# A change to a kernel

A Trainium2 kernel in raw Bass. Each change is traced through the code before it is run; then its result is given, and at the end why.

## The inputs

From the reference program:

~~~python
D_MODEL = 1024
BATCH = 1
SEQ = 512
DEPTH = 1
MIX_WIDTH = D_MODEL
CONV_WIDTH = MIX_WIDTH // 2
CONV_GROUPS = 8
CONV_K = 3
RET_WIDTH = MIX_WIDTH - CONV_WIDTH
RET_HEADS = 4
RET_HEAD_DIM = RET_WIDTH // RET_HEADS
RET_CHUNK = 128
ROPE_BASE = 10000.0
D_FF = 4 * D_MODEL
NORM_EPS = 1e-6
IN_COLS = 3 * CONV_WIDTH + 4 * RET_WIDTH
HEAD_DIM = 64
N_FOX_HEADS = 8
N_DSA_HEADS = 8
N_IDX_HEADS = 4
IDX_DIM = 64
TOPK_MAX = 256
Q_BLOCK = 128
N_BUCKETS = 32
MAX_DISTANCE = 128
D_FF_2 = 4 * D_MODEL
EPS = 1e-6
FOX_W = N_FOX_HEADS * HEAD_DIM
DSA_W = N_DSA_HEADS * HEAD_DIM
SPLIT_SIZES = [
    FOX_W, FOX_W, FOX_W,
    N_FOX_HEADS,
    DSA_W, DSA_W, DSA_W,
    N_IDX_HEADS * IDX_DIM,
    IDX_DIM,
    N_IDX_HEADS,
    D_MODEL, D_MODEL,
]
D_IN = int(sum(SPLIT_SIZES))
SPLIT_POINTS = [int(v) for v in np.cumsum(SPLIT_SIZES)[:-1]]
_drawn_inputs = setup_inputs
def setup_inputs(seed=0):
    out = dict(first_inputs(seed))
    for name, value in second_inputs(seed + 1).items():
        if name != "x":
            out[name + "_2"] = value
    return out
def setup_inputs(seed=0):
    import zlib
    import numpy as np
    out = dict(_drawn_inputs(seed))
    spreads = {}
    factors = {'ret_norm_g': 2.887,
     'g_norm1_2': 5.156,
     'b_forget_2': 7.234,
     'g_norm2_2': 3.928,
     'g_final_2': 2.906}
    for name, (base, spread) in spreads.items():
        noise = np.random.default_rng([zlib.crc32(name.encode()), seed]).standard_normal(out[name].shape)
        drawn = base * np.exp(spread * noise) if base else spread * noise
        out[name] = __import__('jax').numpy.asarray(drawn.astype(out[name].dtype))
    for name, factor in factors.items():
        out[name] = (out[name] * factor).astype(out[name].dtype)
    return out
~~~

## The kernel

This version passes the check below. Parts that the changes do not touch are left out, as marked.

~~~python
from contextlib import ExitStack
import concourse.bass as bass
import numpy as np
from concourse import mybir
F32 = mybir.dt.float32
F32R = mybir.dt.float32r
BF16 = mybir.dt.bfloat16
ALU = mybir.AluOpType
ACT = mybir.ActivationFunctionType
P = 128
T = 512
NT = T // P
D = 1024
KC = D // P
QW = D // 2
NQ = QW // P
DFF = 4 * D
NF = DFF // D
HEADS = 8
HD = 64
# ... lines 21 to 25 left out
BUCKETS = 32
NREL = T + P
MASKED = -3.0e38
TAKEN = -3.4e38
SA, SB, TR, OU = 4, 5, 6, 7
# ... lines 31 to 41 left out
VAT = {}
# ... lines 43 to 46 left out
NVEC = _n
# ... lines 48 to 56 left out
TAT = {}
_n = 0
for _name, _cols in TABS:
    TAT[_name] = _n
    _n += _cols
NTAB = _n
SMALL = TAT["onehot"]
# ... lines 64 to 98 left out
    def __init__(self, before, n, k, dmas=()):
# ... lines 100 to 105 left out
    def turn(self, s, i):
        return self.base[s] + i
    def landed(self, s, i):
        return self.raws[s] + 16 * self.dmas[s] * (i + 1)
def build(nc, tab, x, norm1_g, w_in, conv_w, conv_norm_g, ret_norm_g, w_out, norm2_g, w_up, w_down,
# ... lines 111 to 121 left out
    st_idx = Stage(st_mlp, 1, 3, [1, 1, 3])
# ... lines 123 to 131 left out
    bias_rows = nc.dram_tensor("bias_rows", [HEADS, P, NREL], F32).ap()
# ... lines 133 to 135 left out
    with ctx:
        def sb(name, shape, dt=F32, where=ctx):
            return where.enter_context(nc.sbuf_tensor(name, shape, dt))
        sems = {}
        def sem(name):
            if name not in sems:
                sems[name] = ctx.enter_context(nc.semaphore(name))
            return sems[name]
# ... lines 144 to 150 left out
        scores.close()
# ... lines 152 to 154 left out
        small = sb("small", [P, SMALL])
        ident = small[:, TAT["ident"]:TAT["ident"] + P]
        group64 = small[:, TAT["group64"]:TAT["group64"] + P]
        identb, causalb = sb("identb", [P, P], BF16), sb("causalb", [P, P], BF16)
        ones = sb("ones", [P, P])
        ones_r, group_r = sb("ones_r", [P, P], F32R), sb("group_r", [P, P], F32R)
        epsc, spare = sb("epsc", [P, 1]), sb("spare", [P, 1])
        vec = sb("vec", [P, NVEC])
# ... lines 163 to 166 left out
        bfor = sb("bfor", [HEADS, 1])
# ... lines 168 to 170 left out
        odd = ExitStack()
        probt_odd = sb("probt_odd", [P, TURNED], where=odd)
        prob_evens = sb("prob_evens", [P, 2, KEYROW], where=odd)
        odd.close()
        nt = sb("nt", [P, 3, T])
        nsq = sb("nsq", [P, 2, T])
        nrs = sb("nrs", [P, T])
# ... lines 178 to 186 stand in the diff
        start.close()
        acc = sb("acc", [P, 6 * D], where=one)
        mix = ExitStack()
        rope = sb("rope", [P, 2, T], where=mix)
        cosr, sinr = rope[:, 0, :], rope[:, 1, :]
        ccs = sb("ccs", [P, T], where=mix)
# ... lines 193 to 200 stand in the diff
        turned_done = ExitStack()
        sq_hi = sb("sq_hi", [P, T], F32R, where=turned_done)
        sb("sg_kept", [P, T], where=turned_done)
        sq_lo = sb("sq_lo", [P, T], F32R, where=turned_done)
        turned_done.close()
        osb, sg, silu = sb("osb", [P, T], where=mix), sb("sg", [P, T], where=mix), sb("silu", [P, T], where=mix)
        prod, ycv = sb("prod", [P, T + 2], where=mix), sb("ycv", [P, T], where=mix)
        r1 = sb("r1", [P, T], where=mix)
        r1sq = qf
# ... lines 210 to 215 stand in the diff
        vtoks = sb("vtoks", [P, 2, NT, QW], where=merge)
        q_up, q_dn = sb("q_up", [P, 4, T], F32R, where=merge), sb("q_dn", [P, 4, T], F32R, where=merge)
        merge.close()
        m_hi, m_lo = sb("m_hi", [P, KC, T], F32R, where=two), sb("m_lo", [P, KC, T], F32R, where=two)
        keys_done = ExitStack()
        gates = sb("gates", [P, 4, T], where=keys_done)
        keys_done.close()
        merged = ExitStack()
# ... lines 224 to 226 left out
        merged.close()
# ... lines 228 to 230 left out
        index = ExitStack()
        qi, ki = sb("qi", [P, 2, T], where=index), sb("ki", [P, T], where=index)
        fw = sb("fw", [P, T], where=index)
        index.close()
# ... lines 235 to 237 left out
        two.close()
        last = ExitStack()
        xrow = sb("xrow", [P, NT, D], where=last)
        otok = sb("otok", [P, NT, D], where=last)
        last.close()
        ps = ctx.enter_context(nc.psum_tensor("ps", [P, 8, T], F32))
# ... lines 244 to 247 left out
        bank_free = [sem(f"bank_free{s}") for s in range(SLOTS)]
        def turned(dst, i):
            return bass.AP(dst[:].tensor, dst[:].offset + i * P, [dst[:].ap[0], [KEYROW, i + 1], [1, P]])
# ... lines 251 to 254 left out
        def _(sp):
# ... lines 256 to 267 left out
                             x[0].rearrange("(i p) c -> p i c", p=P)[:, :, c * D // NT:(c + 1) * D // NT]
                             ).then_inc(sem(f"x_in{c}"), 16)
# ... lines 270 to 287 stand in the diff
                             ).then_inc(done, 16)
            x_load(0)
# ... lines 290 to 294 left out
            for name, n in VECS[1:]:
# ... lines 296 to 299 left out
                    src = src.rearrange("a (j p) -> (a j) p", p=P)
                else:
# ... lines 302 to 319 stand in the diff
            def ada_load(q, d, i, b):
                sp.wait_ge(sem(f"ada_used{b}"), q * 4 + 2 * d + i + 1)
# ... lines 322 to 335 stand in the diff
                        load(st_mlp, s, q * 4 + i, (whole, cols(w_up, q * D + i * 4 * P + s * P)))
                        if s == 0:
                            ada_load(q, 0, i, 1)
                        if s == 2:
                            ada_load(q, i, 1 - i, 0)
                for i in range(2):
                    for s in range(4):
                        src = w_down.rearrange("(q k p) n -> q p k n", q=NF, p=P)[
                            ds(q, 1), :, :, ds(i * 4 * P + s * P, P)].rearrange("q p k n -> p (q k) n")
                        load(st_mlp, s, q * 4 + 2 + i, (whole, src))
                        if s == 0:
# ... lines 347 to 355 stand in the diff
            load(st_idx, 1, 0, (whole, cols(w_in_2, W2_QI + P)))
            load(st_idx, 2, 0, (lambda d: d[:, :, 0:HD], cols(w_in_2, W2_KI, HD)),
                 (lambda d: d[:, :, HD:HD + HEADS], cols(w_in_2, W2_F, HEADS)),
                 (lambda d: d[:, :, HD + 32:HD + 32 + IDX_HEADS], cols(w_in_2, W2_WI, IDX_HEADS)))
# ... lines 360 to 365 left out
                load(st_att, 0, g, (whole, cols(w_in_2, at_q + g % NQ * P)))
                load(st_att, 1, g, (whole, cols(w_in_2, at_k + g % NQ * P)))
# ... lines 368 to 373 stand in the diff
                else:
                    src = bass.AP(bias_rows.tensor, P - 1 + 2 * (p - NQ) * P * NREL,
                                  [[NREL - 1, P], [P * NREL, 2], [1, T]])
                sp.dma_start(dst, src).then_inc(sem("tab_in"), 16)
            value_loads(0, W2_FV)
# ... lines 379 to 385 stand in the diff
            sp.wait_ge(sem("ada_ready"), 3)
            sp.dma_start(gate_vec.rearrange("(m p) -> p m", p=P), ada[:, 5 * KC:6 * KC], allow_slow_non_contiguous=True
# ... lines 388 to 398 left out
            with sp.Fori(0, KC // 4) as i:
# ... lines 400 to 403 left out
            for dst, src in ((gate_row, gate_vec), (gfin_row, g_final_2)):
                sp.dma_start(dst[:], bass.AP(src.tensor, src.offset, [[0, P], [1, D]])).then_inc(sem("rows_in"), 16)
            with sp.Fori(0, NF) as q:
                with sp.Fori(0, 2) as i:
                    for s in range(4):
                        load(st_mlp2, s, q * 4 + i, (whole, cols(w_mlp1_2, q * D + i * 4 * P + s * P)))
                with sp.Fori(0, 2) as r:
                    for s in range(4):
                        src = w_mlp2_2.rearrange("(q k p) n -> q p k n", q=NF, p=P)[
# ... lines 413 to 423 left out
        def _(pool):
            for s in range(1, SLOTS):
                pool.sem_inc(lo_ready[s], 1)
            pool.memset(ones[:], 1.0).then_inc(sem("const"), 1)
# ... lines 428 to 452 left out
        def _(pe):
            def unit(st, s, i, r_hi, r_lo, chunk_ready=None, part=(0, KC), cols=P, ks=range(KC), bank=None,
                     opens=True, closes=True):
# ... lines 456 to 468 left out
                if closes:
                    last.then_inc(used[s], 1)
            def square_sum(name, between=None):
                pe.wait_ge(sem("total"), sums_before(name) + KC)
                pe.matmul(ps[:, SA, :], ones[:], nt[:, 2, :], start=True, stop=False)
                if between:
                    between()
# ... lines 476 to 490 stand in the diff
                    last = pe.matmul(ps[:, TR, 2 * i:2 * i + 2], nsq[:, (KC - 1) % 2, i * P:(i + 1) * P], gones[:],
                                     start=False, stop=(i == NT - 1))
                last.then_inc(sem("norm_sum"), 1)
            def roots_turned(half):
                bank, src, done = ((SA, nrs, "norm_rinv"), (3, nsq[:, 0, :], "rinv_f"))[half]
                for i in range(NT):
                    t = slice(i * P, (i + 1) * P)
                    pe.wait_ge(sem("roots_spread"), NT * (1 + half) + i + 1)
                    last = pe.transpose(ps[:, bank, t], src[:, t], ident)
                last.then_inc(sem(done), 1)
            def two_units(st, i, r_hi, r_lo, chunk_ready, ks=range(KC), part=(0, KC), lag=0):
                for step in range(part[0], part[1] + lag):
                    for s in range(2):
                        n = step - lag * s
                        if part[0] <= n < part[1]:
                            unit(st, s, i, r_hi, r_lo, chunk_ready if s == 0 else None, part=(n, n + 1), ks=ks,
                                 opens=(n == 0), closes=(n == KC - 1))
            for s in range(SLOTS):
                pe.sem_inc(used[s], 1)
            def turn_in(i, m):
                return pe.transpose(ps[:, SA + m % 4, i * P:(i + 1) * P], xtok[:, i, m * P:(m + 1) * P], ident)
            pe.wait_ge(sem("const"), 1)
            for _ in range(9):
                pe.matmul(ps[:, NT - 1, 0:P], ones[:], ones[:], start=True, stop=True)
            pe.wait_ge(sem("gain_in"), 32)
            pe.transpose(ps[:, KC - 1, 0:KC], vrow[0:KC, :], ident[0:KC, 0:KC]).then_inc(sem("gain_turned"), 1)
            def turn_chunks(c):
                pe.wait_ge(sem(f"x_in{c}"), 16)
                for m in (2 * c, 2 * c + 1):
# ... lines 520 to 523 left out
                    for i in range(NT):
                        last = turn_in(i, m)
# ... lines 526 to 536 stand in the diff
                    t = slice(b * P, (b + 1) * P)
                    last = pe.matmul(ps[:, SA, t], kf[:, t], qf[:, t], start=True, stop=True)
                last.then_inc(sem("ret_s"), 1)
                for b in range(NT - 1):
                    last = pe.transpose(ps[:, SB, b * P:(b + 1) * P], kf[:, b * P:(b + 1) * P], ident)
                last.then_inc(sem("ret_s"), 1)
            def ret_states(p):
# ... lines 544 to 546 left out
                for b in range(NT - 1):
                    last = pe.matmul(ps[:, TR, b * P:(b + 1) * P], ktok[:, b * P:(b + 1) * P], vtok[:, b, ds(p * P, P)],
                                     start=True, stop=True)
                last.then_inc(sem("ret_o"), 1)
            def ret_out(p):
                pe.wait_ge(sem("sdec_ready"), NT * p + NT)
                for i in range(NT):
                    t = slice(i * P, (i + 1) * P)
                    last = pe.matmul(ps[:, OU, t], sdec[:, t], vtok[:, i, ds(p * P, P)], start=True, stop=(i == 0))
                    if i > 0:
                        last = pe.matmul(ps[:, OU, t], qf[:, t], state[:, i - 1, :], start=False, stop=True)
                last.then_inc(sem("ret_o"), 1)
            def unit_and_out(st, j, p):
                unit(st, 0, j, u_hi, u_lo, part=(0, 3), closes=False)
                ret_states(p)
                unit(st, 0, j, u_hi, u_lo, part=(3, KC - 1), opens=False, closes=False)
# ... lines 563 to 614 left out
            unit(st_ret, 0, 0, u_hi, u_lo, part=(0, 2), closes=False)
            pe.wait_ge(sem("x_ready"), KC)
            pe.wait_ge(sem("roots_spread"), NT)
            for i in range(NT):
# ... lines 619 to 628 stand in the diff
                ret(j, j - 1)
            def conv_sum(p):
                pe.wait_ge(sem("csq_ready"), p + 1)
                if p == NQ - 1:
                    pe.matmul(ps[:, SB, :], group64, nsq[:, 1, :], start=True, stop=True
# ... lines 634 to 636 left out
                pe.matmul(ps[:, SB, :], group_r[:], sq_hi[:], start=True, stop=False)
                pe.matmul(ps[:, SB, :], group_r[:], sq_lo[:], start=False, stop=True).then_inc(sem("conv_sum"), 1)
# ... lines 639 to 641 left out
            for j, cut in ((1, 5), (2, 3), (3, 0)):
                unit(st_conv, 0, j, u_hi, u_lo)
                unit(st_conv, 1, j, u_hi, u_lo)
                if cut:
                    unit(st_conv, 2, j, u_hi, u_lo, part=(0, cut), closes=False)
# ... lines 647 to 687 left out
            with pe.Fori(0, 2) as i:
                mlp_down(st_mlp, "mlp", 0, i)
            mlp_parts(st_mlp, "mlp", "n2", 1, NF - 1)
            with pe.Fori(0, 2) as i:
                mlp_up(st_mlp, "n2", NF - 1, i)
            mlp_down(st_mlp, "mlp", NF - 1, 0)
            def ada_rows(n, at, opens=True, closes=True):
                for g in range(4):
                    j = 4 * n + g
                    last = pe.matmul(ps[32 * g:32 * g + 32, SB, :], pick[:, 32 - at:64 - at], acc[:, j * QW:(j + 1) * QW],
                                     start=opens, stop=closes)
                if closes:
                    last.then_inc(sem("ada_sum"), 1)
            def ada_turned(half):
                pe.wait_ge(sem("arow_ready"), half + 1)
                for b in range(4):
                    last = pe.transpose(ps[:, (OU, SB)[half], b * P:(b + 1) * P], adaw[:, half, b * P:(b + 1) * P], ident)
# ... lines 705 to 707 left out
            ada_rows(0, 0)
            for s in range(4):
                unit(st_mlp, s, NF * 4 - 1, y_hi, y_lo)
# ... lines 711 to 720 stand in the diff
                for k in range(KC):
                    c = slice(k * P, (k + 1) * P)
# ... lines 723 to 733 left out
                    pe.matmul(ps[:, OU, :], w_hi[:, 2, c], u_hi[:, k, :], start=(k == 0), stop=False)
# ... lines 735 to 740 left out
                for k in range(KC):
                    pe.matmul(ps[:, OU, :], w_hi[:, 2, k * P:(k + 1) * P], u_lo[:, k, :], start=False, stop=False)
                pe.wait_ge(lo_ready[2], st.turn(2, 0) + 1)
                for k in range(KC):
                    last = pe.matmul(ps[:, OU, :], w_lo[:, 2, k * P:(k + 1) * P], u_hi[:, k, :], start=False, stop=(k == KC - 1))
# ... lines 746 to 770 left out
            def idx_scores(n):
# ... lines 772 to 777 left out
                pe.matmul(ps[:, SA + n % 2, 0:(i + 1) * P], qi[b:b + HD, h // 2, i * P:(i + 1) * P],
                          ki[b:b + HD, 0:(i + 1) * P], start=True, stop=True).then_inc(sem("idx_s"), 1)
# ... lines 780 to 803 left out
            def pv(p, i):
# ... lines 805 to 808 left out
                for j in range(i + 1):
                    for hh in range(2):
                        b = HD * hh
                        at = j * KEYROW + i * P
                        last = pe.matmul(ps[b:b + HD, OU, i * P:(i + 1) * P],
                                         vtoks[:, p // NQ, j, p % NQ * P + b:p % NQ * P + b + HD],
                                         probts[hh][:, at:at + P], start=(j == 0), stop=(j == i))
                last.then_inc(sem("att_o"), 1)
            def pairs(st, s, i):
                def one(k0):
                    return lambda: unit(st, s, i, u_hi, u_lo, part=(k0, k0 + 2), opens=(k0 == 0), closes=(k0 + 2 == KC))
                return [one(k0) for k0 in range(0, KC, 2)]
            def value_slot(r, s, between=None):
# ... lines 822 to 832 left out
                if s < SLOTS - 1:
                    for kk in range(2):
# ... lines 835 to 840 stand in the diff
                        if between:
                            between()
                else:
                    for i in range(NT):
                        block(0, i)
                        block(1, i).then_inc((sem("values"), used[s])[i == NT - 1], 1)
                        if between and i == 1:
                            between()
            n = 0
            def two_scores():
                nonlocal n
                for _ in range(2):
# ... lines 853 to 862 left out
            for _ in range(KC + LOOK - 2):
# ... lines 864 to 1001 left out
        def _(act):
            def cast(st, s, i):
# ... lines 1004 to 1008 left out
                act.activation(w_hi[:, s, :], raw[:, s, :], ACT.Copy).then_inc(hi_ready[s], 1)
# ... lines 1010 to 1022 left out
            def row_copy(n, bank, i, c):
                act.wait_ge(sem("x_turned"), KC + n + 1)
                act.activation(xrow[:, i, c * QW:(c + 1) * QW], ps[:, bank, :], ACT.Copy).then_inc(sem("xrow_ready"), 1)
            def ada_row_copy(half):
                act.wait_ge(sem("ada_sum"), 2 * half + 1)
                act.activation(adaw[:, half, 0:QW], ps[:, SB, :], ACT.Copy).then_inc(sem("arow_ready"), 1)
            def norm(name, shift):
                if name == "n3":
                    act.wait_ge(sem("both_sums"), 2)
                    act.activation(rinv[:, 0:NT], mneg[:, 0:NT], ACT.Sqrt).then_inc(sem("norm_root"), 1)
                    act.wait_ge(sem("both_sums"), 3)
                    act.activation(rinv[:, NT:2 * NT], mneg[:, NT:2 * NT], ACT.Sqrt).then_inc(sem("norm_root"), 1)
                    act.wait_ge(sem("both_sums"), 5)
                    act.wait_ge(sem("const"), 2)
                    for i in range(NT):
                        act.activation(nsq[:, 0, i * P:(i + 1) * P], ones[:], ACT.Copy, scale=rinv[:, NT + i:NT + i + 1]
                                       ).then_inc(sem("roots_spread"), 1)
                else:
                    row_copy(0, SB, 0, 0)
                    act.wait_ge(sem("norm_sum"), NORMS.index(name))
                    act.activation(nrs[:], ps[:, SA, :], ACT.Sqrt, bias=epsc[:, 0:1], scale=1.0 / D
                                   ).then_inc(sem("norm_root"), 1)
                    for m in range(KC):
                        if m == 0:
                            row_copy(1, TR, 1, 0)
                        act.wait_ge(sem("norm_t"), KC * SHIFTED.index(name) + m + 1)
                        act.activation(u_hi[:, m, :], xg[:, m, :], ACT.Copy).then_inc(sem("norm_hi"), 1)
                        if 2 <= m <= 4:
                            row_copy(m, (OU, 2, 3)[m - 2], (2, 0, 1)[m - 2], (0, 1, 1)[m - 2])
                    return
                for m in range(KC):
                    act.wait_ge(sem("norm_t"), KC * SHIFTED.index(name) + m + 1)
                    act.activation(u_hi[:, m, :], nt[:, m % 3, :], ACT.Identity,
# ... lines 1056 to 1061 stand in the diff
            act.dma_start(vrow[0:KC, :], norm1_g.rearrange("(j p) -> j p", p=P)).then_inc(sem("gain_in"), 16)
            act.dma_start(small[:, P:SMALL], tab[:, P:SMALL]).then_inc(sem("small_in"), 16)
            act.wait_ge(sem("const"), 2)
            fetch_sqrt()
            def first_half(half):
                c = slice(half * QW, (half + 1) * QW)
                act.wait_ge(*((sem("w_first"), 16) if half == 0 else (raw_ready[0], 16)))
                act.activation(w_hi[:, 0, c], raw[:, 0, c], ACT.Copy).then_inc(hi_ready[0], 1)
            def value_evac(st, r, i0=0, i1=NT):
                for i in range(i0, i1):
# ... lines 1072 to 1075 left out
                    if st is st_rv:
                        act.activation(vtok[:, i, :], ps[:, i, :], ACT.Copy, scale=rootc[:, i:i + 1]).then_inc(bank_free[i], 1)
                    else:
                        act.activation(vtoks[:, r - 1, i, :], ps[:, i, :], ACT.Copy).then_inc(bank_free[i], 1)
            first_half(0)
            act.wait_ge(sem("gain_ready"), 1)
            for m in range(KC):
                act.wait_ge(sem("x_turned"), m + 1)
                act.activation(u_hi[:, m, :], ps[:, SA + m % 4, :], ACT.Copy,
                               scale=vec[:, VAT["norm1_g"] + m:VAT["norm1_g"] + m + 1]).then_inc(sem("norm_hi"), 1)
# ... lines 1086 to 1097 left out
            act.activation(rootc[:], rootc[:], ACT.Sqrt, bias=epsc[:, 0:1], scale=1.0 / D
# ... lines 1099 to 1101 left out
            value_evac(st_rv, 0, 0, 2)
            cast(st_ret, 2, 0)
# ... lines 1104 to 1114 stand in the diff
                act.activation(ktok[:], ps[:, SB, 0:KEYROW], ACT.Copy, scale=onward[:, ds(p, 1)]
                               ).then_inc(sem("ktok_ready"), 1)
            def osq(p):
                act.wait_ge(sem("ret_o"), 2 * p + 2)
                for i in range(NT):
                    t = slice(i * P, (i + 1) * P)
                    act.activation(nsq[:, 0, t], ps[:, OU, t], ACT.Square, scale=outward[:, ds(p, 1)], accum_out=rowsum[:, i:i + 1]
                                   ).then_inc(sem("ret_sq"), 1)
            def ret_root(p):
                act.wait_ge(sem("ret_sq"), NT * p + NT)
                act.activation(rinv[:, 0:NT], rowsum[:, 0:NT], ACT.Sqrt, bias=epsc[:, 0:1], scale=1.0 / P
                               ).then_inc(sem("ret_root"), 1)
            def ret_hi(p):
                act.wait_ge(sem("ret_y"), p + 1)
                act.activation(y_hi[:, ds(NQ + p, 1), :], nt[:, 1:2, :], ACT.Copy).then_inc(sem("ret_hi"), 1)
# ... lines 1130 to 1157 left out
            def conv_hi(p):
                act.wait_ge(sem("conv_t"), p + 1)
                act.activation(y_hi[:, ds(p, 1), :], nt[:, 0:1, :], ACT.Copy).then_inc(sem("conv_hi"), 1)
# ... lines 1161 to 1178 left out
            for i in range(KC // 4):
                for s in range(4):
# ... lines 1181 to 1184 left out
                    act.wait_ge(sem("vec_ready"), 1)
                    act.activation(u_hi[:, ds(i * 4 + s, 1), :], xres[:, ds(i * 4 + s, 1), :], ACT.Copy,
                                   scale=vec[:, ds(VAT["norm2_g"] + i * 4 + s, 1)]).then_inc(sem("norm_hi"), 1)
                    square("n2", i * 4 + s, "x_mixed", 0, s)
            def mlp(st, name, next_norm):
# ... lines 1190 to 1234 left out
                def sum_rounded(s):
                    if s == 1:
                        act.activation(sq_hi[:], nt[:, 2, :], ACT.Copy).then_inc(sem("sum_hi"), 1)
# ... lines 1238 to 1268 left out
            act.activation(rfin[:], ps[:, 3, :], ACT.Copy).then_inc(sem("root_f"), 1)
            for s in range(2):
                ahead(st_idx, s + 1, 0)
            for s in range(2):
                act.wait_ge(used[s], st_idx.turn(s, 0) + 1)
                act.activation(qi[:, s, P:T], ps[:, s, P:T], ACT.Copy).then_inc(bank_free[s], 1)
            act.wait_ge(used[2], st_idx.turn(2, 0) + 1)
            act.activation(fw[0:HD, :], ps[HD:P, OU, :], ACT.Copy).then_inc(sem("fw_ready"), 1)
            act.activation(ki[0:HD, :], ps[0:HD, OU, :], ACT.Copy).then_inc(sem("ki_ready"), 1)
            act.activation(ki[HD:P, :], ps[0:HD, OU, :], ACT.Copy).then_inc(sem("ki_ready"), 1)
# ... lines 1279 to 1281 left out
            for s in range(3):
                act.wait_ge(bank_free[s], st_idx.turn(s, 0) + 1)
                act.sem_inc(sem("qi_ready"), 1)
            act.wait_ge(sem("fgate_abs"), 1)
            act.activation(nt[0:HEADS, 1, :], nt[0:HEADS, 1, :], ACT.Exp, scale=-1.0).then_inc(sem("fgate_act"), 1)
# ... lines 1287 to 1289 left out
            def relu(n):
                i = n // IDX_HEADS + 1
                act.wait_ge(sem("idx_s"), n + 1)
                act.activation(ps[:, SA + n % 2, 0:(i + 1) * P], ps[:, SA + n % 2, 0:(i + 1) * P], ACT.Relu,
                               scale=HD ** -0.5).then_inc(sem("relu_ready"), 1)
            def q_hi(g, dup):
                at = 2 * (g % 2)
                if not dup:
                    act.wait_ge(used[0], st_att.turn(0, g) + 1)
                    act.activation(q_up[0:HD, at, :], ps[0:HD, 0, :], ACT.Copy).then_inc(sem("q_hi"), 1)
                    act.activation(q_up[HD:P, at + 1, :], ps[HD:P, 0, :], ACT.Copy).then_inc(sem("q_hi"), 1)
                else:
                    act.activation(q_up[HD:P, at, :], ps[0:HD, 0, :], ACT.Copy).then_inc(sem("q_hi"), 1)
                    act.activation(q_up[0:HD, at + 1, :], ps[HD:P, 0, :], ACT.Copy).then_inc(sem("q_hi"), 1)
            def k_hi(g):
                at = 2 * (g % 2)
                act.wait_ge(used[1], st_att.turn(1, g) + 1)
                act.activation(k_both[0:HD, at, :], ps[0:HD, 1, :], ACT.Copy).then_inc(sem("k_hi"), 1)
                act.activation(k_both[HD:P, at + 1, :], ps[HD:P, 1, :], ACT.Copy).then_inc(sem("k_hi"), 1)
            def exps(p, n):
                act.wait_ge(sem("att_logit"), 8 * p + n + 1)
                act.activation(prob(n), prob(n), ACT.Exp, bias=mneg[:, n:n + 1], scale=-1.0,
                               accum_out=rowsum[:, n:n + 1]).then_inc(sem("att_exp"), 1)
            def turned_last(p):
                act.wait_ge(sem("att_t"), 8 * p + 7)
                wait(act, sem("att_o"), NT * p)
                act.activation(turned(probt_even, NT - 1), ps[:, TURNS[0], :].rearrange("p (j t) -> p j t", t=P), ACT.Copy
                               ).then_inc(sem("probt_ready0"), 1)
            def turned_odd(p, i):
# ... lines 1319 to 1321 left out
                act.activation(turned(probt_odd, i), ps[:, TURNS[1], 0:keys].rearrange("p (j t) -> p j t", t=P), ACT.Copy
                               ).then_inc(sem("probt_ready1"), 1)
# ... lines 1324 to 1339 stand in the diff
            value_evac(st_val, 1, 2, NT)
            ahead(st_val, 0, 1)
            ahead(st_val, 1, 1)
            act.wait_ge(sem("forget_ready"), 1)
# ... lines 1344 to 1350 stand in the diff
            k_hi(0)
            ahead(st_att, 1, 0)
# ... lines 1353 to 1359 left out
            def gate_copy(s):
                act.wait_ge(used[s], st_bra.turn(s, 0) + 1)
                act.activation(gates[:, s, :], ps[:, s, :], ACT.Copy).then_inc(bank_free[s], 1)
# ... lines 1363 to 1371 left out
            def m_round(m):
                act.wait_ge(sem("merged"), m + 1)
                act.activation(m_hi[:, m, :], nt[:, 2, :], ACT.Copy).then_inc(sem("m_hi"), 1)
# ... lines 1375 to 1479 left out
        def _(dve):
# ... lines 1481 to 1496 left out
            def norm(name, gain, shift):
                if name == "n3":
                    dve.wait_ge(sem("norm_sum"), NORMS.index(name))
                    f, g = ps[:, TR, 0:2 * NT:2], ps[:, TR, 1:2 * NT:2]
                    dve.tensor_scalar(mneg[:, 0:NT], f, EPS / D, EPS * EPS, ALU.mult, ALU.add
                                      ).then_inc(sem("both_sums"), 1)
                    dve.wait_ge(sem("both_sums"), 1)
                    dve.scalar_tensor_tensor(mneg[:, 0:NT], g, 1.0 / D, mneg[:, 0:NT], ALU.mult, ALU.add
                                             ).then_inc(sem("both_sums"), 1)
                    dve.tensor_scalar(mneg[:, NT:2 * NT], f, 1.0 / D, EPS, ALU.mult, ALU.add
                                      ).then_inc(sem("both_sums"), 1)
                    for half in range(2):
                        c = slice(half * NT, (half + 1) * NT)
                        dve.wait_ge(sem("norm_root"), ROOTED.index(name) + 1 + half)
                        dve.reciprocal(rinv[:, c], rinv[:, c]).then_inc(sem("both_sums"), 1)
                        if half:
                            break
                        dve.wait_ge(sem("both_sums"), 4)
# ... lines 1515 to 1549 left out
            dve.tensor_copy(identb[:], ident).then_inc(sem("masks"), 1)
            dve.memset(prod[:, 0:2], 0.0).then_inc(sem("masks"), 1)
            dve.wait_ge(sem("gain_turned"), 1)
            dve.tensor_copy(vec[:, 0:KC], ps[:, KC - 1, 0:KC]).then_inc(sem("gain_ready"), 1)
# ... lines 1554 to 1562 left out
            dve.tensor_copy(causalb[:], small[:, TAT["causal"]:TAT["causal"] + P]).then_inc(sem("masks"), 1)
            dve.wait_ge(sem("const"), 1)
            dve.tensor_copy(ones_r[:], ones[:]).then_inc(sem("masks"), 1)
# ... lines 1566 to 1578 left out
            dve.wait_ge(sem("vec_ready"), 1)
# ... lines 1580 to 1597 left out
            def ret_states(p):
                dve.wait_ge(sem("ret_o"), 2 * p + 1)
                dve.tensor_copy(state[:, 0, :], ps[:, TR, 0:P]).then_inc(sem("sdec_ready"), 1)
                for b in range(1, NT - 1):
                    dve.wait_ge(sem("sdec_ready"), NT * p + b + 1)
                    dve.scalar_tensor_tensor(state[:, b, :], state[:, b - 1, :], apart[:, ds(p, 1)],
                                             ps[:, TR, b * P:(b + 1) * P], ALU.mult, ALU.add).then_inc(sem("sdec_ready"), 1)
# ... lines 1605 to 1713 left out
            def ada_piece(q, d, i, b):
# ... lines 1715 to 1718 left out
                c = vec[:, ds(VAT["c_2"] + 2 * q + d, 1)]
# ... lines 1720 to 1725 left out
            def wout(st, scale, done, next_norm, gained=False):
                clear_total(next_norm)
                for i in range(KC // 4):
                    for s in range(4):
                        m = i * 4 + s
                        add(st, i, s, m, m, scale(m), done)
# ... lines 1732 to 1735 left out
                                              ).then_inc(sem("gained"), 1)
                        if i * 4 + s < KC - 1:
# ... lines 1738 to 1744 stand in the diff
            dve.tensor_tensor(nt[:, 2, :], nt[:, 2, :], nsq[:, (KC - 1) % 2, :], ALU.add).then_inc(sem("sum_full"), 1)
            def modulation(half):
# ... lines 1747 to 1749 left out
                turned_ada = ps[:, (OU, SB)[half], :].rearrange("p (b g r) -> p g b r", b=4, g=4)
                for n in range(1 + half):
                    c = slice(a + 16 * n, a + 16 * (n + 1))
                    dve.tensor_tensor(ada[:, c].rearrange("p (g b) -> p g b", g=4), turned_ada[:, :, :, n],
                                      vec[:, VAT["b_ada_2"]:VAT["b_ada_2"] + 6 * KC][:, c].rearrange("p (g b) -> p g b", g=4),
# ... lines 1755 to 1757 left out
                dve.scalar_tensor_tensor(gain[:], ada[:, at:at + KC], 1.0, vec[:, g_at:g_at + KC],
                                         ALU.add, ALU.mult).then_inc(sem("gains"), 1)
                if half == 0:
                    dve.wait_ge(sem("gains"), 1)
                    dve.tensor_tensor(gain1[:], gain1[:], vec[:, VAT["final_norm_g"]:VAT["final_norm_g"] + KC],
# ... lines 1763 to 1819 left out
            def mlp_rows():
# ... lines 1821 to 1869 left out
                for s in range(SLOTS):
                    dve.wait_ge(raw_ready[s], st.landed(s, NF * 4 - 1))
# ... lines 1872 to 1893 left out
                def last_front():
                    dve.wait_ge(used[1], st.turn(1, NF * 4 - 1) + 1)
# ... lines 1896 to 1898 left out
                def last_quarter(h):
                    if h == 0:
                        dve.wait_ge(sem("values"), q * 2 * (NT - 1) + (VALUES + NT - 1 + NT))
                    else:
                        dve.wait_ge(used[SLOTS - 1], st.turn(SLOTS - 1, NF * 4 - 1) + 1)
# ... lines 1904 to 1925 left out
            dve.tensor_tensor(gsq[:], vec[:, VAT["final_norm_g"]:VAT["final_norm_g"] + KC],
                              vec[:, VAT["final_norm_g"]:VAT["final_norm_g"] + KC], ALU.mult).then_inc(sem("squares"), 1)
            dve.wait_ge(sem("squares"), 2)
            dve.tensor_copy(gones[:, 0:1], ones[:, 0:1]).then_inc(sem("squares"), 1)
# ... lines 1930 to 1945 left out
            dve.memset(q_dn[0:HD, 1:4:2, :].bitcast(F32), 0.0).then_inc(sem("q_ready"), 1)
# ... lines 1947 to 1949 left out
            dve.tensor_scalar(nt[0:HEADS, 1, :], f, bfor[:, 0:1], None, ALU.add).then_inc(sem("fgate_log"), 1)
            dve.tensor_scalar(nt[0:HEADS, 2, :], f, bfor[:, 0:1], 0.0, ALU.add, ALU.min).then_inc(sem("fgate_log"), 1)
# ... lines 1952 to 1954 left out
            dve.memset(nrs[0:HEADS, :], 1.0).then_inc(sem("fgate_abs"), 1)
# ... lines 1956 to 2006 left out
            def logits(p, n):
# ... lines 2008 to 2012 left out
                if p < NQ:
                    tab = tab2[:, 2 * (p % 2) + n % 2, 0:keys]
                else:
                    tab = tab2[:, 2 * (p % 2) + n % 2, T - keys:T]
# ... lines 2017 to 2135 left out
~~~

## The check

Each version is built for the chip and then run in the instruction-level simulator with its race detector on. The run must end, and the outputs must be finite and agree with the reference within bounds. A version can fail by a data race, a semaphore race, a deadlock, NaN or inf, wrong values, a read of memory that it has not written, or a refusal by the build. The simulator fills memory that was never written with NaN and refuses most reads of bytes that still belong to an earlier tile.

## Change 1, to the kernel above

~~~diff
--- before.py
+++ after.py
@@ -178,9 +178,6 @@
         one = ExitStack()
         fades = sb("fades", [P, P + 4 * NQ], where=one)
         keep, within, onward, apart, outward = [fades[:, 0:P]] + [fades[:, P + n * NQ:P + (n + 1) * NQ] for n in range(4)]
-        rows_made = ExitStack()
-        fbrow = sb("fbrow", [HEADS, NREL], where=rows_made)
-        rows_made.close()
         start = ExitStack()
         xtok = sb("xtok", [P, NT, D], where=start)
         vtok = sb("vtok", [P, NT, QW], where=start)
@@ -193,8 +190,6 @@
         qf, kf = sb("qf", [P, T], where=mix), sb("kf", [P, T], where=mix)
         pre = ExitStack()
         vrow = sb("vrow", [NVEC, P], where=pre)
-        oneh = sb("oneh", [BUCKETS, NREL], where=pre)
-        rbias = sb("rbias", [BUCKETS, HEADS], where=pre)
         pre.close()
         sdec = sb("sdec", [P, T], where=mix)
         ktok, state = sb("ktok", [P, KEYROW], where=mix), sb("state", [P, NT - 1, P], where=mix)
@@ -210,6 +205,10 @@
         mix.close()
         adaw = sb("adaw", [P, 2, 6 * D // 4], where=one)
         gones, pick = sb("gones", [P, 2], where=one), sb("pick", [P, 64], where=one)
+        fbrow = sb("fbrow", [HEADS, NREL], where=one)
+        sb("squares_kept", [P, 3 * T + P], where=one)
+        oneh = sb("oneh", [BUCKETS, NREL], where=one)
+        rbias = sb("rbias", [BUCKETS, HEADS], where=one)
         one.close()
         two = ExitStack()
         merge = ExitStack()
@@ -270,18 +269,6 @@
             def ret_loads(j):
                 for s, at in enumerate([W1_RQ, W1_RK, W1_RG]):
                     load(st_ret, s, j, (whole, cols(w_in, at + j * P)))
-            def brow_copy():
-                sp.wait_ge(sem("brow_read"), 2)
-                sp.dma_start(bias_rows[:, 0:1, :],
-                             bass.AP(fbrow[:].tensor, fbrow[:].offset, [fbrow[:].ap[0], [0, 1], [1, NREL]])
-                             ).then_inc(sem("brow_out"), 16)
-            def brow_spread(j):
-                if j == 0:
-                    sp.wait_ge(sem("brow_out"), 16)
-                h = 2 * j * P * NREL
-                sp.dma_start(bass.AP(bias_rows.tensor, h + NREL, [[P * NREL, 2], [NREL, P - 1], [1, NREL]]),
-                             bass.AP(bias_rows.tensor, h, [[P * NREL, 2], [0, P - 1], [1, NREL]])
-                             ).then_inc(sem("brow_out"), 16)
             def value_rows(s, k0, k1, done):
                 sp.dma_start(raw[:, s, k0 * QW:k1 * QW].rearrange("p (k m) -> p k m", m=QW),
                              w_in.rearrange("(k p) n -> p k n", p=P)[:, 2 * s + k0:2 * s + k1, W1_RV:W1_RV + QW]
@@ -302,18 +289,14 @@
                     src = src.rearrange("(j p) -> j p", p=P)
                 sp.dma_start(vrow[VAT[name]:VAT[name] + n, :], src
                               ).then_inc(sem("vrow_in"), 16)
-            sp.dma_start(oneh[:], tab[0:BUCKETS, TAT["onehot"]:TAT["onehot"] + NREL]).then_inc(sem("bias_in"), 16)
-            sp.dma_start(rbias[:], rel_bias_2).then_inc(sem("bias_in"), 16)
             sp.dma_start(bfor[:], b_forget_2.rearrange("(h a) -> h a", a=1)).then_inc(sem("rope_in"), 16)
             sp.dma_start(rope[:], tab[:, TAT["cos"]:TAT["cos"] + 2 * T].rearrange("p (a t) -> p a t", a=2)
                           ).then_inc(sem("rope_in"), 16)
             ret_loads(0)
             sp.dma_start(fades[:], tab[:, TAT["keep"]:TAT["keep"] + P + 4 * NQ]).then_inc(sem("decay_in"), 16)
             ret_loads(1)
-            brow_copy()
             with sp.Fori(2, NQ) as j:
                 ret_loads(j)
-            brow_spread(0)
             with sp.Fori(0, NQ) as j:
                 for s, at in enumerate([W1_CC, W1_CH, W1_CB]):
                     load(st_conv, s, j, (whole, cols(w_in, at + j * P)))
@@ -322,14 +305,15 @@
                 src = w_ada_2.rearrange("(q k p) n -> q k p n", q=NF, p=P)[
                     ds(q, 1), d, :, ds(i * 3 * D + b * 3 * D // 2, 3 * D // 2)]
                 sp.dma_start(adaw[:, b, :], src.rearrange("q p n -> p (q n)")).then_inc(sem(f"ada_in{b}"), 16)
-            brow_spread(1)
             for i in range(KC // 4):
                 for s in range(4):
                     load(st_out, s, i, (whole, cols(w_out, i * 4 * P + s * P)))
                     if i == 1 and s == 2:
                         sp.wait_ge(sem("mix_done"), 1)
                         ada_load(0, 0, 0, 0)
-            brow_spread(2)
+                        sp.dma_start(oneh[:], tab[0:BUCKETS, TAT["onehot"]:TAT["onehot"] + NREL]
+                                     ).then_inc(sem("bias_in"), 16)
+                        sp.dma_start(rbias[:], rel_bias_2).then_inc(sem("bias_in"), 16)
             def quarter(q, last=False):
                 for i in range(2):
                     for s in range(4):
@@ -347,9 +331,7 @@
                             ada_load(q, 1, i, 1)
                         if s == 2 and not (last and i == 1):
                             ada_load(q + i, 1 - i, 1 - i, 0)
-            quarter(0)
-            brow_spread(3)
-            with sp.Fori(1, NF - 1) as q:
+            with sp.Fori(0, NF - 1) as q:
                 quarter(q)
             quarter(NF - 1, True)
             load(st_idx, 0, 0, (whole, cols(w_in_2, W2_QI)))
@@ -368,6 +350,8 @@
             def tab_load(p):
                 if p >= 2:
                     sp.wait_ge(sem("att_logit"), 8 * (p - 1))
+                if p == NQ:
+                    sp.wait_ge(sem("brow_out"), 16 * (NQ + 1))
                 dst = tab2[:, 2 * (p % 2):2 * (p % 2) + 2, :]
                 if p < NQ:
                     src = bass.AP(forget_rows.tensor, 2 * p * T, [[0, P], [T, 2], [1, T]])
@@ -379,7 +363,6 @@
             value_loads(1, W2_DV)
             att_loads(0)
             sp.wait_ge(sem("ada_sum"), 4)
-            sp.wait_ge(sem("brow_out"), 16 * (NQ + 1))
             sp.wait_ge(sem("forget_out"), 16)
             tab_load(0)
             tab_load(1)
@@ -476,15 +459,14 @@
                 pe.wait_ge(sem("norm_sq"), sums_before(name) + KC)
                 pe.matmul(ps[:, SA, :], ones[:], nsq[:, (KC - 1) % 2, :], start=False, stop=True
                           ).then_inc(sem("norm_sum"), 1)
-            def both_sums():
+            def both_sums(between):
                 pe.wait_ge(sem("total_f"), KC)
                 pe.wait_ge(sem("total"), sums_before("n3") + KC)
                 for i in range(NT):
                     t = slice(i * P, (i + 1) * P)
                     pe.matmul(ps[:, TR, 2 * i:2 * i + 1], nt[:, 1, t], ones[:, 0:1], start=(i == 0), stop=False)
                     pe.matmul(ps[:, TR, 2 * i + 1:2 * i + 2], nt[:, 2, t], ones[:, 0:1], start=False, stop=False)
-                for _ in range(2):
-                    pe.matmul(ps[:, SB, 0:2 * P], ones[:], small[:, 0:2 * P], start=True, stop=True)
+                between()
                 pe.wait_ge(sem("norm_sq"), sums_before("n3") + KC)
                 pe.wait_ge(sem("squares"), 4)
                 for i in range(NT):
@@ -526,11 +508,13 @@
                     last.then_inc(sem("x_turned"), 1)
             def bias_rows_made():
                 pe.wait_ge(sem("bias_in"), 32)
-                pe.matmul(ps[0:HEADS, SB, :], rbias[:], oneh[:, 0:T], start=True, stop=True)
-                pe.matmul(ps[0:HEADS, OU, 0:P], rbias[:], oneh[:, T:NREL], start=True, stop=True
+                pe.wait_ge(bank_free[2], st_idx.turn(2, 0))
+                pe.matmul(ps[0:HEADS, 2, :], rbias[:], oneh[:, 0:T], start=True, stop=True)
+                pe.matmul(ps[0:HEADS, TR, 2 * P:3 * P], rbias[:], oneh[:, T:NREL], start=True, stop=True
                           ).then_inc(sem("brow_done"), 1)
+            def vectors_turned():
                 pe.wait_ge(sem("vrow_in"), 16 * (len(VECS) - 1))
-                pe.transpose(ps[:, OU, P:P + NVEC], vrow[:], ident[0:NVEC, 0:NVEC]).then_inc(sem("brow_done"), 1)
+                pe.transpose(ps[:, OU, 0:NVEC], vrow[:], ident[0:NVEC, 0:NVEC]).then_inc(sem("vec_turned"), 1)
             def ret_scores(p):
                 pe.wait_ge(sem("qk_ready"), 2 * p + 2)
                 for b in range(NT):
@@ -619,10 +603,9 @@
                 last = pe.transpose(ps[:, SA, i * P:(i + 1) * P], osb[:, i * P:(i + 1) * P], ident)
             last.then_inc(sem("gain_turned"), 1)
             unit(st_ret, 0, 0, u_hi, u_lo, part=(2, KC), opens=False)
-            bias_rows_made()
+            vectors_turned()
             unit(st_ret, 1, 0, u_hi, u_lo)
             unit(st_ret, 2, 0, u_hi, u_lo)
-            pe.wait_ge(sem("brow_read"), 2)
             pe.wait_ge(sem("vec_ready"), 1)
             ret_scores(0)
             with pe.Fori(1, NQ) as j:
@@ -711,10 +694,10 @@
                 if s == 1:
                     ada_turned(0)
             pe.wait_ge(sem("acc_done"), PIECES + 1)
-            both_sums()
-            ada_rows(1, 0, closes=False)
+            both_sums(lambda: ada_rows(1, 0, closes=False))
             ada_rows(2, 1, opens=False)
             roots_turned(0)
+            bias_rows_made()
             roots_turned(1)
             def idx_units():
                 st, q = st_idx, slice(P, T)
@@ -835,6 +818,8 @@
                         for i in range(NT):
                             if s == 0 and kk == 0:
                                 pe.wait_ge(bank_free[i], st_idx.turn(2, 0) if r == 0 and i == 2 else st_val.turn(i, r))
+                                if r == 0 and i == 2:
+                                    pe.wait_ge(sem("brow_read"), 1)
                             last = block(kk, i)
                         if kk == 1:
                             last.then_inc(used[s], 1)
@@ -1056,6 +1041,13 @@
                                    bias=ada[:, shift + m:shift + m + 1]).then_inc(sem("norm_hi"), 1)
                     if m == 2:
                         ada_row_copy(1)
+                    if m == 4:
+                        act.wait_ge(sem("brow_done"), 1)
+                        act.activation(fbrow[:, 0:T], ps[0:HEADS, 2, :], ACT.Copy, scale=HD ** 0.5
+                                       ).then_inc(sem("brow_read"), 1)
+                    if m == 6:
+                        act.activation(fbrow[:, T:NREL], ps[0:HEADS, TR, 2 * P:3 * P], ACT.Copy, scale=HD ** 0.5
+                                       ).then_inc(sem("brow_read"), 1)
             for s in range(1, SLOTS):
                 act.sem_inc(hi_ready[s], 1)
             act.dma_start(small[:, 0:P], tab[:, 0:P]).then_inc(sem("gain_in"), 16)
@@ -1104,11 +1096,8 @@
             value_evac(st_rv, 0, 2, NT)
             act.wait_ge(sem("gain_turned"), 2)
             act.activation(r1[:], ps[:, SA, :], ACT.Copy).then_inc(sem("r1_ready"), 1)
-            act.wait_ge(sem("brow_done"), 1)
-            act.activation(fbrow[:, 0:T], ps[0:HEADS, SB, :], ACT.Copy, scale=HD ** 0.5).then_inc(sem("brow_read"), 1)
-            act.wait_ge(sem("brow_done"), 2)
-            act.activation(fbrow[:, T:NREL], ps[0:HEADS, OU, 0:P], ACT.Copy, scale=HD ** 0.5).then_inc(sem("brow_read"), 1)
-            act.activation(vec[:, KC:NVEC], ps[:, OU, P + KC:P + NVEC], ACT.Copy).then_inc(sem("vec_ready"), 1)
+            act.wait_ge(sem("vec_turned"), 1)
+            act.activation(vec[:, KC:NVEC], ps[:, OU, KC:NVEC], ACT.Copy).then_inc(sem("vec_ready"), 1)
             def keys_turned(p):
                 act.wait_ge(sem("decay_in"), 16)
                 act.wait_ge(sem("ret_s"), 2 * p + 2)
@@ -1324,16 +1313,31 @@
             def y_evac(p):
                 act.wait_ge(sem("att_o"), NT * (p + 1))
                 act.activation(y_hi[:, ds(p, 1), :], ps[:, OU:OU + 1, :], ACT.Copy).then_inc(sem("att_hi"), 1)
+            def brow_copy():
+                act.wait_ge(sem("brow_read"), 2)
+                act.dma_start(bias_rows[:, 0:1, :],
+                              bass.AP(fbrow[:].tensor, fbrow[:].offset, [fbrow[:].ap[0], [0, 1], [1, NREL]])
+                              ).then_inc(sem("brow_out"), 16)
+            def brow_spread(j):
+                if j == 0:
+                    act.wait_ge(sem("brow_out"), 16)
+                h = 2 * j * P * NREL
+                act.dma_start(bass.AP(bias_rows.tensor, h + NREL, [[P * NREL, 2], [NREL, P - 1], [1, NREL]]),
+                              bass.AP(bias_rows.tensor, h, [[P * NREL, 2], [0, P - 1], [1, NREL]])
+                              ).then_inc(sem("brow_out"), 16)
             ahead(st_val, 0, 0)
+            brow_copy()
             relu(0)
             relu(1)
             ahead(st_val, 1, 0)
             for n in range(2, 6):
                 relu(n)
             ahead(st_val, 2, 0)
+            brow_spread(0)
             for n in range(6, 10):
                 relu(n)
             ahead(st_val, 3, 0)
+            brow_spread(1)
             relu(10)
             value_evac(st_val, 1, 0, 2)
             relu(11)
@@ -1344,7 +1348,9 @@
             act.dma_start(forget_rows, nt[0:HEADS, 1, :]).then_inc(sem("forget_out"), 16)
             ahead(st_val, 2, 1)
             ahead(st_val, 3, 1)
+            brow_spread(2)
             value_evac(st_val, 2)
+            brow_spread(3)
             q_hi(0, False)
             q_hi(0, True)
             ahead(st_att, 0, 0)
@@ -1738,7 +1744,6 @@
                             add_square(next_norm, i * 4 + s)
                         if gained and i == 1 and s % 2:
                             ada_piece(0, 0, 0, s // 2)
-            dve.wait_ge(sem("brow_out"), 16)
             wout(st_out, lambda m: 1.0, "x_mixed", "n2", gained=True)
             dve.wait_ge(sem("norm_sq"), sums_before("n2") + KC)
             dve.wait_ge(sem("total"), sums_before("n2") + KC)
~~~

### Trace

**Step 1. Hunks in order.**
- `rows_made` scope removed. `oneh` and `rbias` leave `pre`. `fbrow`, a filler `squares_kept`, `oneh` and `rbias` are placed in `one` after `adaw`, `gones`, `pick`.
- SP: `brow_copy`/`brow_spread` definitions and calls go. The `oneh`/`rbias` loads move behind `mix_done`. The quarter loop starts at 0. The `brow_out` wait moves into `tab_load(NQ)`.
- PE: `both_sums(between)` runs `ada_rows(1, 0)` in place of two filler matmuls on SB. `bias_rows_made` moves to bank 2 and TR 256:384, between the two `roots_turned`. `vectors_turned` uses OU and `vec_turned`. The `brow_read` 2 wait goes. `value_slot` gains a `brow_read` 1 wait.
- ACT: `fbrow` copies move into norm n3 at m == 4 and m == 6. `vec` is copied from OU KC:NVEC. The copy and spreads are issued on ACT.
- DVE: the `brow_out` 16 wait is removed.

**Step 2. Does the new placement hit live data?** Offsets in floats from the base of `one`: `fades` 0..144, `acc` 144..6288, `adaw` 6288..9360, `gones`/`pick` to 9426, `fbrow` 9426..10066, `squares_kept` 10066..11730, `oneh` 11730..12370, `rbias` to 12378.
The `mix` side starts at 6288: `rope` to 7312, `ccs` 7824, `qf`/`kf` 8848, `sdec` 9360, `ktok` 9744 (KEYROW is the width of three transposed blocks, 384), `state` 10128. Then `sq_hi` 10128..10640, `sg_kept` to 11152, `sq_lo` to 11664. `sq_hi` is still written in the MLP by `sum_rounded`, so it must survive. The filler covers 10066..11730 and contains all of 10128..11664, with 62 and 66 floats to spare for padding. `fbrow` lies over `ktok` and `state`, and its first write is in norm n3, long after the mixers. Space does not grow: `mix` reaches `r1` at 13202, beyond 12378.

**Step 3. Is the `oneh` load ordered after `prod`/`ycv`?** `prod` is 11664..12178 and `ycv` is 12178..12690; both overlap `oneh`. The load follows `sp.wait_ge(sem("mix_done"), 1)`. The increment is left out. The same wait is what guards `adaw` over `rope` and `ccs`, and no wait other than `ada_used1` is printed for `adaw[:, 1]` over `qf`, `kf` and `sdec`. That fits an increment at the end of the mixers, though the unseen line is not proof.

**Step 4. Vector turn.** PE writes `ps[:, OU, 0:NVEC]` and increments `vec_turned`; ACT waits 1 and reads KC:NVEC, the columns that `vec` needs. The removed PE wait on `brow_read` 2 protected SB, now unwritten here, and OU. PE still waits `vec_ready` 1 before `ret_scores(0)`, which comes after both the OU read and the `r1` read of SA on ACT's strict FIFO. `vrow` under `sdec` is read before `vec_ready` too.

**Step 5. `both_sums` with `ada_rows` inside.** The group open in TR has its first start at i == 0. `ada_rows(1, 0)` starts groups in SB, another bank, so its clearing of written-bits does not reach TR. `ada_rows(2, 1, opens=False)` then adds in SB. SB's former reader is ACT's `ada_row_copy(0)`, and `ada_turned(0)` waited `arow_ready` 1. `acc` is covered by `acc_done` PIECES + 1, which precedes `both_sums`. The closing `ada_sum` stays with the second call.

**Step 6. Does the start in TR 256:384 hurt the sums at TR 0:8?** A start clears bits, not data, and the sums are complete. A bank conflict here would be with DVE's reads of TR. DVE reads it in its first three `both_sums` operations, then waits `both_sums` 4 before spreading the roots. `roots_turned(0)` waits `roots_spread` 5..8, so DVE's TR reads are finished before `bias_rows_made`.

**Step 7. Bank 2.** PE waits `bank_free[2]` at `st_idx.turn(2, 0)`, the state after the MLP's last evacuation. Does idx unit 2 use bank 2? ACT reads its result from `ps[HD:P, OU, :]` and `ps[0:HD, OU, :]`, so it does not. The next writer is `value_slot` with r == 0, i == 2, which waits `brow_read` 1, the increment of the bank 2 read. For TR, ACT reads it at m == 6, ahead of its `norm_hi` for m == 7; an idx unit cannot finish without chunk 7, so later PE writes to TR come after. Meanwhile PE works in 0, 1, OU, SB and 3.

**Step 8. Deadlock?** ACT at m == 4 waits `brow_done` 1. PE reaches that after `roots_turned(0)`, needing `bias_in` 32 (two SP loads placed in the `st_out` loop) and `bank_free[2]`. ACT's own root spreads precede its m loop, so `roots_turned(0)` and `(1)` need nothing from m ≥ 4. DVE's shifts need the turned roots and ACT's `norm_hi`, and PE waits for none of them before `brow_done`. No cycle appears. `brow_done` now totals 1, and both printed uses need only 1.

**Step 9. Is `fbrow` intact until `brow_copy`?** ACT writes `qi`, `ki` and `fw` between. Base of `two`: `m_hi`/`m_lo` fill 0..8192, and `gates` in `keys_done` is 8192..10240. Three lines before `index` are left out; if they hold `k_both` of four planes, `index` begins at 10240 or above, clear of 10066. The name `keys_done` points that way; the printed lines do not settle it. `k_both` would cover `fbrow`, but `k_hi(0)` runs after `brow_spread(0)` on ACT, which waited `brow_out` 16, the full count that the Trainium skill's DMA page requires for landed data. `q_dn`'s memset ends at 8192, below `fbrow`.

**Step 10. DRAM counts.** The copy gives 16, four spreads give 64; total 80 = 16 * (NQ + 1), waited at p == NQ, the first load from `bias_rows`. The wait for 16 is made with only the copy issued. All spreads are issued before `q_hi(0)`, so SP's wait at p == 4 cannot block ACT. The removed SP wait guarded only these rows: p 0..3 read `forget_rows`. The removed DVE wait guarded the old `fbrow` under later data; that placement no longer exists. Row and descriptor shapes are unchanged, and ACT is an HWDGE issuer.

**Step 11. Operands.** The matmuls are fp32, 512 and 128 columns, each within one bank. ACT reads PSUM into SBUF on 8 partitions from 0, with the same scale as before. All legal.

**Step 12. Weighing.** No failure was followed to its end. The riskiest new access is the late PSUM use of bank 2 and TR; it is closed by `pe.wait_ge(sem("brow_read"), 1)` and by the `norm_hi` order. What remains is overlay with unseen buffers in `two` and the unseen `mix_done`. The exact size of `squares_kept` suggests that the layout was computed. The forecast is that the version passes.

Verdict before the run: it passes the check (chance of passing: 83 in 100).

### Result

The version passed the check. It also gave the right result on a Trainium2 chip.

## Why change 1 passed

A near version read memory that it had not written, or went out of bounds:

~~~text
RuntimeError: Attempt to read data for sbuf tensor oneh (id: 67) accessed memory that's potentially conflicting with
  - sq_hi (line 138, 
~~~

From that version to this one:

~~~diff
--- before.py
+++ after.py
@@ -207,4 +207,5 @@
         gones, pick = sb("gones", [P, 2], where=one), sb("pick", [P, 64], where=one)
         fbrow = sb("fbrow", [HEADS, NREL], where=one)
+        sb("squares_kept", [P, 3 * T + P], where=one)
         oneh = sb("oneh", [BUCKETS, NREL], where=one)
         rbias = sb("rbias", [BUCKETS, HEADS], where=one)
~~~

The change moves `oneh` from `pre` to the end of `one`. Its bytes must then live from the SP load after `sp.wait_ge(sem("mix_done"), 1)` until the two matmuls of `bias_rows_made`, which read `oneh[:, 0:T]` and `oneh[:, T:NREL]` just before `roots_turned(1)`. In between the MLP writes `sq_hi` (`act.activation(sq_hi[:], nt[:, 2, :], ACT.Copy)` in `sum_rounded`).

In floats from the base of `one`, not counting padding, `fbrow` ends at 10066. With KEYROW taken as 384, `sq_hi` is 10128..10640 and `sq_lo` ends at 11664. The line that keeps them apart is `sb("squares_kept", [P, 3 * T + P], where=one)`: 1664 floats, 10066..11730, so `oneh` starts past both. Without it `oneh` is 10066..10706 and covers all of `sq_hi`. The near version lacks only that line, and its message names this pair: a read of `oneh` conflicting with `sq_hi`.

The deciding rule, that the simulator refuses most reads of bytes last written under another tensor's name, comes from the check and the message; the overlap comes from the code's allocation order. The version itself passed the simulator and gave the right result on the chip.

The trace in hindsight. Step 2 decided it: it placed the filler over 10128..11664 and gave the reason, that `sq_hi` is written in the MLP. Its sums recount correctly, with 62 and 66 floats to spare. Step 8 is false at "both printed uses need only 1": the new code prints one wait on `brow_done`, at m == 4, and m == 6 has none; the total of 1 increment is right.

Step 2 took KEYROW as 384, whose definition is left out. Step 3 rested on the unseen increment of `mix_done`, step 9 on unseen lines before `index`. The clean run shows that neither overlay does damage in this version.

To carry over. When a buffer moves into an arena shared by closed scopes, add up its offsets against every overlaid tensor written between its load and its last read, including late ones such as `sq_hi`, and check that an unnamed filler spans them all.
